# A change to a kernel

A Trainium2 kernel in raw Bass. Each change is traced through the code before it is run; then its result is given, and at the end why.

## The inputs

From the reference program:

~~~python
D_MODEL = 1024
BATCH = 1
SEQ = 256
DEPTH = 1
HEAD_DIM = 64
RWKV_HEADS = 12
RWKV_WIDTH = RWKV_HEADS * HEAD_DIM
DECAY_LORA = 64
ICLR_LORA = 64
GATE_LORA = 128
ATTN_GROUPS = ((128, 1), (512, 4), (2048, 16))
HEADS_PER_GROUP = 4
ATTN_HEADS = HEADS_PER_GROUP * len(ATTN_GROUPS)
ATTN_WIDTH = ATTN_HEADS * HEAD_DIM
ATTN_OUT_WIDTH = HEADS_PER_GROUP * HEAD_DIM
ATTN_BLOCK = 128
ROPE_THETA = 10000.0
D_FF = -(-8 * D_MODEL // (3 * 256)) * 256
SHIFT_WIDTH = 3 * RWKV_WIDTH + DECAY_LORA + ICLR_LORA + GATE_LORA
IN_WIDTH = SHIFT_WIDTH + 3 * ATTN_WIDTH + 2 * D_MODEL
NORM_EPS = 1e-6
GN_EPS = 64e-5
DEPTH_2 = 2
HEAD_DIM_2 = D_MODEL // 16
NSA_HEADS = 8
NSA_KV_GROUPS = 2
FOX_HEADS = 4
MOBA_HEADS = 4
MIX_WIDTH = (NSA_HEADS + FOX_HEADS + MOBA_HEADS) * HEAD_DIM_2
ROPE_DIM = HEAD_DIM_2 // 4
ROPE_THETA_2 = 500000.0
CMP_LEN = 32
CMP_STRIDE = 16
CMP_HIDDEN = 4 * HEAD_DIM_2
SLC_LEN = 64
SLC_TOPN = 8
WIN = 512
MOBA_BLOCK = 256
MOBA_TOPK = 3
QBLOCK = 128
def setup_inputs(seed=0):
    out = dict(first_inputs(seed))
    for name, value in second_inputs(seed + 1).items():
        if name != "x":
            out[name + "_2"] = value
    return out
def setup_inputs(seed=0):
    import zlib
    import numpy as np
    out = dict(_drawn_inputs(seed))
    spreads = {}
    factors = {'g_post_mix': 3.297,
     'w2': 8.0,
     'k_k': 3.583,
     'k_a': 2.856,
     'lnx_w': 4.956,
     'lnx_b': 8.0,
     'g_pre_ffn': 2.757,
     'g_post_ffn': 4.017,
     'norm_g_2': 3.259,
     'b_ada_2': 5.547,
     'fox_fbias_2': 64.0,
     'cmp_pos_2': 6.478}
    for name, (base, spread) in spreads.items():
        noise = np.random.default_rng([zlib.crc32(name.encode()), seed]).standard_normal(out[name].shape)
        drawn = base * np.exp(spread * noise) if base else spread * noise
        out[name] = __import__('jax').numpy.asarray(drawn.astype(out[name].dtype))
    for name, factor in factors.items():
        out[name] = (out[name] * factor).astype(out[name].dtype)
    return out
~~~

## The kernel

This version passes the check below. Parts that the changes do not touch are left out, as marked.

~~~python
import math
from contextlib import ExitStack
import numpy as np
import concourse.bass as bass
from concourse import mybir
F32 = mybir.dt.float32
F32R = mybir.dt.float32r
I32 = mybir.dt.int32
ACT = mybir.ActivationFunctionType
ALU = mybir.AluOpType
AX = mybir.AxisListType
P = 128
D = 1024
S = 256
NT = S // P
KD = D // P
# ... lines 17 to 19 left out
HD = 64
SCALE = HD ** -0.5
RW = 768
PAIRS = RW // P
# ... lines 24 to 53 left out
LAYER_AT, LAYER_N = columns(LAYER_WIDTHS)
IN2_WIDTHS = (512, 512, 512, 512, 512, 284)
IN2_AT = tuple(8 * sum(IN2_WIDTHS[:i]) for i in range(len(IN2_WIDTHS)))
def constants():
# ... lines 58 to 65 left out
    row, col = i[:, None], i[None, :]
# ... lines 67 to 117 left out
def rows_chunked(w):
    k, n = w.shape
    return np.ascontiguousarray(w.T.reshape(n // 512, 4, P, k).transpose(0, 2, 1, 3).reshape(n // 512, P, 4 * k))
def layout(inp):
# ... lines 122 to 130 left out
    layers = np.stack([np.concatenate([
        cols(g["b_ada_2"][l]), cols(g["norm_g_2"][l].reshape(-1)), np.broadcast_to(g["fox_fbias_2"][l][None], (P, 4)),
# ... lines 133 to 159 left out
    return {
        "const": const, "params": params, "layers": layers,
        "early": np.concatenate([np.concatenate([g["w2"][0], g["a2"][0]], 0), g["g2"][0], early], 1),
        "x": g["x"][0].reshape(NT, P, D).transpose(1, 0, 2).reshape(P, NT * D),
        "pos": g["positions_2"], "c": g["c"], "c_2": g["c_2"],
# ... lines 165 to 177 left out
G_GATES = G_MIX1 + 10
G_FFN1 = G_GATES + 8
# ... lines 180 to 183 left out
class Steps:
    def __init__(self, engine, sem):
        self.engine, self.sem, self.base, self.n = engine, sem, 0, 0
# ... lines 187 to 189 left out
    def settle(self):
        self.engine.wait_ge(self.sem, self.base + self.n)
# ... lines 192 to 195 left out
def build(nc, T, out):
    with ExitStack() as ctx:
# ... lines 198 to 205 left out
        hT = sb("hT", [P, KD, S])
        ring = sb("ring", [P, 2, SLOT])
        ring_down = sb("ring_down", [P, 2, 2 * D])
        scratch = sb("scratch", [P, 3072])
        act_t = scratch[:, 0:1024].rearrange("p (b k n) -> p b k n", b=2, k=2)
        silu = scratch[:, 1024:2048].rearrange("p (b n) -> p b n", b=2)
        fin = scratch[:, 2048:3072].rearrange("p (t n) -> p t n", t=2)
        row = sb("row", [P, D])
# ... lines 214 to 217 left out
        mod_gate = sb("mod_gate", [P, 3, KD])
        stat = sb("stat", [P, 48])
        cos2 = sb("cos2", [P, S])
        sin2 = sb("sin2", [P, S])
        raw = sb("raw", [P, 3, S + 2])
        pre = sb("pre", [P, 3, S])
        rot = sb("rot", [P, 2, S])
        now = sb("layer_now", [P, LAYER_N])
# ... lines 226 to 236 left out
        psum = ctx.enter_context(nc.psum_tensor("psum", [P, 8, 512], F32))
        bank = [psum[:, b, :] for b in range(8)]
        early = side = ring_down[:].rearrange("p b n -> p (b n)")
        lora = early[:, 0:2 * RW]
        def K(name, a=0, b=None):
            if name in EARLY_AT:
                at, w = EARLY_AT[name]
                return early[:, at + a:at + (w if b is None else b)]
            at, w = CONST_AT[name]
            return const[:, at + a:at + (w if b is None else b)]
        def PR(name, a=0, b=None):
            at, w = PARAM_AT[name]
            return params[:, at + a:at + (w if b is None else b)]
        def NOW(name, a=0, b=None):
            at, w = LAYER_AT[name]
            return now[:, at + a:at + (w if b is None else b)]
# ... lines 253 to 271 left out
        inv_ns = [a.rearrange("p (m n) -> p m n", m=8) for a in (inv_n, raw[:].rearrange("p a n -> p (a n)")[:, 0:512])]
# ... lines 273 to 278 left out
        sig, merged = arena[:, Z2:Z2 + 4096], arena[:, Z2 + 4096:Z2 + 6144]
# ... lines 280 to 282 left out
        cs = scratch[:, 0:512].rearrange("p (w n) -> p w n", w=2)
        decays = [a.rearrange("p (w c n) -> p w c n", w=2, c=4) for a in (scratch[:, 512:512 + 520], early[:, EARLY_N:EARLY_N + 520])]
        decay_inv = scratch[:, 1032:1544].rearrange("p (w n) -> p w n", w=2)
        kbuf = scratch[:, 1544:2056].rearrange("p (w n) -> p w n", w=2)
        bbuf = scratch[:, 2056:2568].rearrange("p (w n) -> p w n", w=2)
        pre_flat, rot_flat = pre[:].rearrange("p a n -> p (a n)"), rot[:].rearrange("p a n -> p (a n)")
        state = pre_flat[:, 0:384].rearrange("p (w c n) -> p w c n", w=2, c=3)
        trans = pre_flat[:, 384:640].rearrange("p (w c n) -> p w c n", w=2, c=2)
        krs = [[a.rearrange("p (h k n) -> p h k n", h=2, k=2) for a in pair]
# ... lines 292 to 297 stand in the diff
        (cm2, v2, gh, ghrep, kcmp, vblk, csm, cpt, f_pos, f_neg, g2sig, ftmp, cst, gt) = places(
            0, 4096, 1592, 64, 256, 16, 512, 256, 256, 256, 256, 48, 48, 64, P)
        o2 = arena[:, 12288:14336]
# ... lines 301 to 313 left out
        s_params, s_const, s_x, s_lora, s_layers, s_c, s_c2 = (sem(n + "_loaded") for n in ("params", "const", "x", "lora", "layers", "c", "c2"))
# ... lines 315 to 330 left out
        cm_full = sem("cm_full")
        cm_evac = sem("cm_evac")
# ... lines 333 to 417 left out
        gn_var = sem("gn_var")
        gn_ms = sem("gn_ms")
# ... lines 420 to 470 left out
        TG, _, _ = tiles(["sigmoid"] * 16, [sig[:, j * S:(j + 1) * S] for j in range(16)])
# ... lines 472 to 474 left out
        CM_G, CM_2 = len(T1), len(T1) + len(TG)
# ... lines 476 to 478 left out
        def since(base, k):
            return base + max(k, 0)
        def behind(base, k):
            return base + k if k > 0 else 0
# ... lines 483 to 494 left out
        NP = NU // 2
        LAST_OF_PAIR = {u[0]: i // 2 for i, u in enumerate(UNITS)}
        S_BANK, T_BANK, O_BANK = ((0, 1), (4, 5)), (7, 2), (3, 6)
# ... lines 498 to 500 left out
        def _(sp):
            sp.dma_start(params[:], T["params"]).then_inc(s_params, 16)
            released = [None, None]
            def load(g, src, release):
                if released[0]:
                    wait(sp, *released[0])
                n = src.shape[-1]
                sp.dma_start(ring[:, g % 2, 0:n], src).then_inc(slot_full[g % 2], 16)
                released[:] = [released[1], release]
            def ffn_split(g, f, done=None):
                up, dn = 2 * FC * f, FC * f
                def step(c, i=0):
                    sp.wait_ge(up_low, up + 2 * (c - 1) + 2 * i)
                    sp.dma_start(ring[:, (g + c) % 2], T["up"][FC * f + c + i]).then_inc(slot_full[(g + c) % 2], 16)
                    sp.wait_ge(dn_low, dn + c - 1 + i)
                    sp.dma_start(ring_down[:, c % 2], T["down"][FC * f + c + i]).then_inc(down_full[c % 2], 16)
                    if f < ADA_FFNS:
                        m = ADA_PER_FFN * f + c - 2
                        for q in range(4):
                            sp.wait_ge(apart_used, 32 + 4 * (m - 1) + q + 1 + 4 * i)
                            sp.dma_start(ada_slot[:, q], T["ada"][ADA1_CHUNKS + m + i, :, q * D:(q + 1) * D]).then_inc(apart_full[q], 16)
                for c in range(2):
                    load(g + c, T["up"][FC * f + c], (up_low, up + 2 * (c + 1)))
                wait(sp, down_done, FC * f)
                if done is not None:
                    sp.wait_ge(bank_full, done)
                for c in range(2):
                    sp.dma_start(ring_down[:, c], T["down"][FC * f + c]).then_inc(down_full[c], 16)
                with sp.Fori(0, FC - 3, 2) as i:
# ... lines 530 to 533 left out
            sp.dma_start(c_row, T["c"].broadcast_to([P, D])).then_inc(s_c, 16)
            load(0, T["ada"][0], (ada_used, 1))
            load(1, T["ada"][1], (ada_used, 2))
            sp.dma_start(x[:], T["x"].rearrange("p (t n) -> p t n", t=NT)).then_inc(s_x, 16)
            sp.dma_start(const[:], T["const"]).then_inc(s_const, 16)
            load(2, T["ada"][2], (ada_used, 3))
            load(3, T["ada"][3], (ada_used, 4))
            g = G_MIX1
            for c in range(8):
                load(g + c, T["in1"][c], (cm_full, 4 * (c + 1)))
                for s in range(4):
                    wait(sp, apart_used, 4 * c + s - 3)
                    sp.dma_start(ada_tile[:, s], T["ada"][FIRST + c, :, s * D:(s + 1) * D]).then_inc(apart_full[s], 16)
                if c == 2:
                    sp.dma_start(early[:, 0:EARLY_N], T["early"]).then_inc(s_lora, 16)
                    sp.dma_start(c2_row[:], T["c_2"].broadcast_to([P, D])).then_inc(s_c2, 16)
            load(g + 8, T["in1"][8], (tm_full, 2))
            load(g + 9, T["in1_v"], (tm_full, 4))
# ... lines 552 to 561 stand in the diff
            for c in range(2):
                load(g + 5 + c, T["w_a"][c], (ym_full, 8 + 4 * (c + 1)))
            load(g + 7, T["w_out"][0], (bank_full, 3))
            ffn_split(G_FFN1, 0, DONE_MIX1 + 4)
            for l in range(LAYERS):
# ... lines 567 to 569 left out
                for c, part in enumerate(IN2_ORDER):
                    a, w = IN2_AT[part], 8 * IN2_WIDTHS[part]
                    used = (cm_full, 48 + 16 * l + 4 * (part + 1)) if part < 4 else (tm_full, 4 + 4 * l + 2 * (part - 3))
                    load(g + c, T["in2"][l, :, a:a + w], used)
                    if c == 1:
                        sp.wait_ge(down_done, FC * (2 + 2 * l))
                        sp.dma_start(side, T["cmp1"][2 * l + 1]).then_inc(side_loaded, 16)
                        sp.wait_ge(apart_used, 32 + 4 * ADA_PER_FFN * (2 * l + 2))
                        sp.dma_start(cmp_side, T["cmp1"][2 * l]).then_inc(cmp_loaded, 16)
                sp.wait_ge(cmp_full, l + 1)
                sp.dma_start(side, T["w_out2"][2 * l + 1]).then_inc(side_loaded, 16)
                load(g + 6, T["w_out2"][2 * l], (bank_full, DONE_MIX2 + PER_LAYER_DONE * l + 3))
                sp.wait_ge(o_ready, 8 * (l + 1))
                sp.dma_start(now[:], T["layers"][l + 1]).then_inc(s_layers, 16)
                ffn_split(g + MIX2_CHUNKS, 2 + 2 * l, DONE_MIX2 + PER_LAYER_DONE * l + 4)
            sp.wait_ge(s_layers, 16 * (LAYERS + 1))
            for t in range(NT):
                sp.wait_ge(y_ready, t + 1)
                sp.dma_start(out[:, t], xn[:, t]).then_inc(s_out, 16)
            sp.wait_ge(s_out, 16 * NT)
        @block.tensor
        def _(pe):
            mm = pe.matmul
            def chunk(g, more=0):
                pe.wait_ge(slot_full[g % 2], full_count(g, more))
                return up_slot(g)
# ... lines 596 to 601 left out
            def gate_row(n, column, part=range(KD)):
                if part[0] == 0:
                    wait(pe, fin_read, 4 * n)
                for k in part:
                    last = mm(bank[2 + k // 4][:, (k % 4) * P:(k % 4 + 1) * P], column[:, k:k + 1].broadcast_to([P, P]), ident,
                              start=True, stop=True)
                if part[-1] == KD - 1:
                    last.then_inc(row_full, 1)
            def hand_over(n, column, mods, behind_ffn):
# ... lines 611 to 613 left out
                gate_row(n, column, range(6))
# ... lines 615 to 617 left out
                gate_row(n, column, range(6, KD))
# ... lines 619 to 621 left out
            def ffn_split(f, n):
                def up_first():
                    def block(h, terms, last_term=False):
                        for j in range(4):
                            dst = bank[4 + j // 2][:, (j % 2) * S:(j % 2 + 1) * S]
                            for k in range(4):
                                a, kt_ = slice(k * 512 + j * P, k * 512 + j * P + P), 4 * h + k
                                for n, (w, r) in enumerate(terms):
                                    last = mm(dst, w[:, h, a], r[:, kt_], start=(kt_ == 0 and j % 2 == 0 and n == 0 and not last_term and h == 0 and w is up_hi),
# ... lines 631 to 644 left out
                def up(c, i=0):
# ... lines 646 to 650 left out
                    for h in range(2):
                        pe.wait_ge(up_low, 2 * FC * f + 2 * c + h + 1 + 2 * i)
                        for j in range(4):
                            dst = bank[4 + 2 * (c % 2) + j // 2][:, (j % 2) * S:(j % 2 + 1) * S]
                            for k in range(4):
                                a, kt_ = slice(k * 512 + j * P, k * 512 + j * P + P), 4 * h + k
                                mm(dst, up_hi[:, h, a], h_hi[:, kt_], start=(kt_ == 0 and j % 2 == 0), stop=False, skip_group_check=True)
                                mm(dst, up_hi[:, h, a], h_lo[:, kt_], start=False, stop=False, skip_group_check=True)
                                last = mm(dst, up_lo[:, h, a], h_hi[:, kt_], start=False, stop=(kt_ == KD - 1), skip_group_check=True)
# ... lines 660 to 680 left out
                    down(1, i)
                    up(3, i)
                    down(2, i)
# ... lines 684 to 694 stand in the diff
                kind, q, r, _ = table[j]
                if r is None:
                    return
                pe.wait_ge(cm_evac, base + j + 1)
                wait(pe, rope_used, since(rbase, r - 1))
                mm(bank[6 + r % 2][:, 0:S], K(kind), raw[:, q % 3, 1:S + 1], start=True, stop=True).then_inc(rope_full, 1)
            def channel_major(g, table, base, rbase):
                for j in range(len(table)):
                    if j % 4 == 0:
                        w = chunk(g + j // 4)
                    tile(table, base, j, w)
                    if j:
                        rotate(table, base, rbase, j - 1)
                    if table is T1 and j == KK_SUMMED:
                        pe.wait_ge(sq_ready, 1)
                        for n in range(3):
                            last = mm(bank[n], K("blockones"), norm_kk[:, n * 512:(n + 1) * 512], start=True, stop=True)
                        last.then_inc(kn_full, 1)
                rotate(table, base, rbase, len(table) - 1)
            def token_half(w, width, b, t):
                for k in range(KD):
                    last = mm(bank[b][:, 0:width], hT[:, k, t * P:(t + 1) * P], w[:, k * width:(k + 1) * width],
                              start=(k == 0), stop=(k == KD - 1))
                last.then_inc(tm_full, 1)
            def token_major(g, width, banks):
                w = chunk(g)
                for t in range(NT):
                    token_half(w, width, banks[t], t)
            def project(g, lhs, sides):
                w0 = chunk(g)
                pe.wait_ge(side_loaded, 16 * sides)
                for t in range(NT):
                    for h, w in enumerate((w0, side)):
# ... lines 728 to 733 stand in the diff
                def qk(i):
                    wait(pe, s1_max, i)
                    for g, (tile, h, _) in enumerate(heads(i)):
                        q, k = qk1[h, tile * S:(tile + 1) * S], qk1[h, (6 + tile) * S:(7 + tile) * S]
                        mm(bank[4 + g][:, 0:P], q[:, 0:P], k[:, 0:P], start=True, stop=True)
                        last = mm(bank[4 + g][:, P:P + S], q[:, P:S], k, start=True, stop=True)
                    last.then_inc(s1_full, 1)
                pe.wait_ge(cm_out, Q1)
# ... lines 742 to 747 stand in the diff
                    for g in range(3):
                        b = bank[(7, 2, 1)[g]]
                        for n in range(3):
                            last = pe.transpose(b[:, n * P:(n + 1) * P], p1[:, i % 2, g, n * P:(n + 1) * P], ident)
# ... lines 752 to 757 stand in the diff
                    for g, (_, _, vc) in enumerate(heads(i)):
                        mm(dst, v1[:, 0, vc:vc + HD], pt1[:, g, 0:S], start=(g == 0), stop=False, skip_group_check=True)
# ... lines 760 to 765 stand in the diff
                for w in range(PAIRS):
                    wait(pe, lr_ready, w - 1)
                    b0, b1 = bank[4 + 2 * (w % 2)], bank[5 + 2 * (w % 2)]
                    c = slice(w * P, (w + 1) * P)
                    mm(b0[:, 0:S], lora[0:64, c], shifted[0:64, 18 * S:19 * S], start=True, stop=True)
# ... lines 771 to 776 stand in the diff
                    w, u, kr = 2 * ps + lp, 4 * ps + n, krs[ps % 2][n // 2]
                    pe.wait_ge(pool_prep, w + 1)
                    pe.wait_ge(dve_prep, w + 1)
                    wait(pe, tr_ready, u)
# ... lines 781 to 808 left out
                def levels(ps):
                    for j in range(len(LEVELS)):
# ... lines 811 to 821 left out
                        if ps < PAIRS // 2 - 1 and j >= 3:
# ... lines 823 to 852 left out
                def tail(ps):
# ... lines 854 to 861 left out
                    if ps < PAIRS // 2 - 1:
# ... lines 863 to 866 left out
                    for kind in range(3):
                        for lp in range(2):
                            for c, z, t in ((0, 0, None), (1, 0, 128), (2, 128, 256)):
                                for e in range(2):
# ... lines 871 to 873 left out
                                    dst = b[:, z + lp * HD:z + (lp + 1) * HD]
                                    if kind == 0:
                                        mm(dst, kp, vv, start=(lp == 0 and c < 2), stop=False, skip_group_check=True)
                                    elif kind == 1:
                                        mm(dst, bp, nw[rows, m, 0:HD], start=False, stop=True, skip_group_check=True)
                                    elif t is not None:
                                        last = mm(b[:, t + lp * HD:t + (lp + 1) * HD], nw[rows, m, HD:P], bp, start=False, stop=True, skip_group_check=True)
                    last.then_inc(zt_full, 1)
                    if ps < PAIRS // 2 - 1:
# ... lines 883 to 899 left out
                                at = (2 * lp + c // 2) * C
                                last = mm(bank[2 + c % 2][half(e), at:at + C], state[half(e), lp, c - 1], krp[lp][half(e), c // 2, 1, half(c % 2)],
                                          start=False, stop=True, skip_group_check=True)
# ... lines 903 to 908 stand in the diff
                pe.wait_ge(pass_done, PAIRS // 2)
# ... lines 910 to 919 stand in the diff
                for n in range(16):
                    if n >= 8 and n % 4 == 0:
                        w = chunk(G_GATES + 5 + (n - 8) // 4)
                    if n == 8:
                        pe.wait_ge(gn_ready, PAIRS)
# ... lines 925 to 932 left out
            def mixer2(l):
                n = 3 + 3 * l
                g = G_LAYER + PER_LAYER * l + FC
                base, qbase, rbase, U = CM_2 + 16 * l, Q1 + Q2 * l, R1 + R2 * l, NP * l
                wait_ht(n)
                def tiles_of(part, w, *js):
                    for j in js:
                        tile(T2, base, j, w)
                        if j % 4:
                            rotate(T2, base, rbase, j - 1)
                w = chunk(g + IN2_ORDER.index(0))
                tiles_of(0, w, 0, 1, 2, 3)
                w = chunk(g + IN2_ORDER.index(4))
                token_half(w, 512, 4, 0)
                rotate(T2, base, rbase, 3)
# ... lines 948 to 953 left out
                w = chunk(g + IN2_ORDER.index(5))
# ... lines 955 to 967 left out
                w = chunk(g + IN2_ORDER.index(1))
# ... lines 969 to 987 left out
                w = chunk(g + IN2_ORDER.index(2))
                tiles_of(2, w, 8)
                rotate(T2, base, rbase, 7)
# ... lines 991 to 1000 left out
                w = chunk(g + IN2_ORDER.index(3))
# ... lines 1002 to 1007 left out
                def qk(p):
# ... lines 1009 to 1011 left out
                    if p == 1:
                        pe.wait_ge(cm_evac, base + 16)
# ... lines 1014 to 1017 left out
                    for qs, ks, at in ((slice(0, P), slice(0, P), 0), (slice(P, S), slice(0, S), P)):
                        width = ks.stop - ks.start
                        both = [(bank[S_BANK[p % 2][u[1]]][:, at:at + width], half(u[1]), u) for u in UNITS[2 * p:2 * p + 2]]
                        for dst, h, (_, _, qt, ktile, _, _, fox) in both:
                            last = mm(dst, cm2[h, qt * S:(qt + 1) * S][:, qs], cm2[h, ktile * S:(ktile + 1) * S][:, ks],
                                      start=True, stop=(fox is None), skip_group_check=True)
                        if both[0][2][6] is not None:
                            for dst, h, u in both:
                                pick = K("fox_row", u[6], u[6] + 1)[h]
                                mm(dst, pick.broadcast_to([HD, P]), f_neg[h, ks], start=False, stop=False, skip_group_check=True)
                            for dst, h, u in both:
                                pick = K("fox_row", u[6], u[6] + 1)[h]
                                last = mm(dst, f_pos[h, qs], pick.broadcast_to([HD, width]), start=False, stop=True, skip_group_check=True)
# ... lines 1031 to 1039 left out
                def pv(p):
# ... lines 1041 to 1043 left out
                    dst = bank[O_BANK[pair % 2]]
                    if first:
                        wait(pe, o_ready, behind(8 * l, pair - 1))
                        if gate is not None:
                            pe.wait_ge(cpt_ready, l + 1)
                            for e in range(2):
                                mm(dst[half(e), 0:S], vblk[:, pair + 4 * e], cpt, start=True, stop=False, skip_group_check=True)
                    for e in range(2):
                        pe.wait_ge(t_ready[e], U + p + 1)
                    for a, b, t in ((0, S, 0), (P, S, 1)):
                        for e in range(2):
                            u, vc = (2 * p + e) % 4, UNITS[2 * p + e][4]
                            src = pt[:, u, 0:S] if t == 0 else pt[:, u, S:S + P]
                            last = mm(dst[half(e), a:b], v2[:, t, vc:vc + HD], src, start=(first and gate is None and t == 0), stop=(final and t == 1),
                                      skip_group_check=True)
                    last.then_inc(pv_full, 1)
                for i in range(NP + 3):
                    if i < NP:
                        qk(i)
                    if i == 0:
                        rotate(T2, base, rbase, 15)
# ... lines 1065 to 1077 left out
            channel_major(G_MIX1, T1, 0, 0)
            pe.wait_ge(kn_clamped, 1)
            token_major(G_MIX1 + 8, 512, (0, 1))
# ... lines 1081 to 1089 stand in the diff
            project(G_GATES + 7, lambda k, t: merged[:, k * S + t * P:k * S + (t + 1) * P], 1)
            hand_over(1, mod_gate[:, 1], 2, False)
            ffn_split(0, 1)
            for l in range(LAYERS):
                hand_over(2 + 3 * l, mod_gate[:, 0], 3 + 2 * l, True)
                ffn_split(1 + 2 * l, 2 + 3 * l)
                hand_over(3 + 3 * l, mod_gate[:, 1], 4 + 2 * l, True)
                mixer2(l)
                hand_over(4 + 3 * l, mod_gate[:, 2], 4 + 2 * l, False)
                ffn_split(2 + 2 * l, 4 + 3 * l)
            gate_row(8, PR("final_g"))
        @block.scalar
        def _(act):
            f = F = act.activation
            def to_row(n):
                act.wait_ge(row_full, n + 1)
                f(row[:], psum[:, 2:4, :].rearrange("p b n -> p (b n)"), ACT.Copy).then_inc(row_ready, 1)
            def high_up(f, g, c, h, i=0):
# ... lines 1108 to 1110 left out
                F(up_hi[:, h], ring[:, (g + c) % 2, h * 2048:(h + 1) * 2048], ACT.Copy).then_inc(up_high, 1)
            def high_down(f, c, i=0):
# ... lines 1113 to 1117 left out
                F(up_hi[:, 1] if c == FC - 1 else dn_hi, ring_down[:, c % 2], ACT.Copy).then_inc(dn_high, 1)
            def ffn_split(f, g, following=None):
                def one(c, i=0):
                    if c < FC - 1:
                        high_up(f, g, c + 1, 0, i)
                    elif following is not None:
# ... lines 1124 to 1137 left out
            def norm(n, sub, mods=None, rows=True, split_of=None):
# ... lines 1139 to 1154 left out
                def modulated(dst, t):
                    for k in range(4):
                        last = f(dst[:, k, t * P:(t + 1) * P], bank[6 + t][:, k * P:(k + 1) * P], ACT.Identity,
                                 bias=mod[:, 24 * sub + k:24 * sub + k + 1], scale=mod_scale[:, sub, k:k + 1])
                    return last
                for t in range(NT):
                    act.wait_ge(ht_full, 4 * n + 2 * t + 1)
                    last = modulated(hT if split_of is None else h_hi, t)
                last.then_inc(ht_act, 1)
                if split_of is not None:
                    high_up(*split_of, 0, 1)
                    for t in range(NT):
                        modulated(hT, t).then_inc(ht_plain, 1)
                if n:
                    to_row(n)
            def channel_major(table, base, qbase, part=range(64)):
                for j, (kind, q, _, dest) in enumerate(table):
                    if j not in part:
                        continue
                    act.wait_ge(cm_full, base + j + 1)
                    if q is not None:
                        wait(act, cm_out, since(qbase, q - 2))
                        dest = raw[:, q % 3, 1:S + 1]
                    f(dest, bank[4 + j % 2][:, 0:S], ACT.Sigmoid if kind == "sigmoid" else ACT.Copy).then_inc(cm_evac, 1)
                    if table is T1 and j == KK_ROOT:
                        act.wait_ge(kn_clamped, 1)
                        f(norm_kk, norm_kk, ACT.Sqrt).then_inc(kn_sqrt, 1)
            def rms_of_output(n, done, downs=None):
                f(stat[:, 31:32], K("ones", 0, 1), ACT.Sqrt)
                for t in range(NT):
                    for j in (2 * t, 2 * t + 1):
                        if j == 3 and downs is not None:
                            act.wait_ge(down_done, downs)
                        else:
                            act.wait_ge(bank_full, done + j + 1)
                        f(xn_flat[:, j * 512:(j + 1) * 512], bank[j], ACT.Square, accum_out=stat[:, 8 + j:9 + j]).then_inc(fss_ready, 1)
# ... lines 1191 to 1196 stand in the diff
                    c = 2 * (i % 2)
                    for q, (a, b) in enumerate(((0, P), (P, 384))):
                        last = f(p1[:, i % 2, :, a:b], p1[:, i % 2, :, a:b], ACT.Exp, bias=nb[:, c + q:c + q + 1], scale=SCALE,
                                 accum_out=rs[:, c + q:c + q + 1])
                    last.then_inc(s1_exp, 1)
                exps(0)
# ... lines 1203 to 1208 stand in the diff
            def rwkv():
# ... lines 1210 to 1216 stand in the diff
                    f(sgw[:, c], b0[:, 0:S], ACT.Sigmoid, bias=PR("w0", w, w + 1))
                    f(iclr[:, c], b1[:, 0:S], ACT.Sigmoid, bias=PR("a0", w, w + 1))
                    f(gate1[:, c], b0[:, S:2 * S], ACT.Copy).then_inc(lr_ready, 1)
# ... lines 1220 to 1225 left out
                def turned(ps, n):
                    act.wait_ge(tr_full, 4 * ps + n + 1)
                    f(vkbs[ps % 2][:, n].rearrange("p k n -> p (k n)"), bank[6][:, 0:384], ACT.Copy)
                    f(avks[ps % 2][:, 2 * n:2 * n + 2, HD:P], bank[6][:, 384:512].rearrange("p (e n) -> p e n", e=2), ACT.Copy).then_inc(tr_ready, 1)
# ... lines 1230 to 1239 stand in the diff
                        for lp in range(2):
                            q = (ps * len(LEVELS) + j) * 2 + lp
                            act.wait_ge(w_full, q + 1)
                            wait(act, p_full, q - 1)
                            f(inv_w[:, 4 * lp:4 * lp + 4].rearrange("p m n -> p (m n)"), bank[lp][:, 0:S], ACT.Copy).then_inc(w_ready, 1)
# ... lines 1245 to 1250 left out
                    for lp in range(2):
                        act.wait_ge(nw_full, 2 * ps + lp + 1)
                        f(nw[:, 4 * lp:4 * lp + 4].rearrange("p m n -> p (m n)"), bank[lp], ACT.Copy, scale=-1.0).then_inc(nw_ready, 1)
# ... lines 1254 to 1256 left out
                    for step, z in ((0, 0), (1, 128)):
                        act.wait_ge(m_full, 2 * ps + step + 1)
                        f(state[:, :, step + 1], bank[1 - step][:, z:z + 128].rearrange("p (w n) -> p w n", w=2), ACT.Copy).then_inc(m_ready, 1)
# ... lines 1260 to 1265 stand in the diff
                base, qbase, U = CM_2 + 16 * l, Q1 + Q2 * l, NP * l
                channel_major(T2, base, qbase, range(0, 4))
                for i, (c0, c1) in enumerate(((0, 512), (512, 796))):
                    for t in range(NT):
                        act.wait_ge(tm_full, 4 + 4 * l + 2 * i + t + 1)
                        f(v2[:, t, c0:c1], bank[4 + 2 * i + t][:, 0:c1 - c0], ACT.Copy).then_inc(tm_ready, 1)
# ... lines 1272 to 1279 left out
                channel_major(T2, base, qbase, range(4, 11))
                act.wait_ge(cs_sub, l + 1)
                f(csm, csm, ACT.Exp, scale=SCALE).then_inc(cs_exp, 1)
                channel_major(T2, base, qbase, range(11, 14))
                act.wait_ge(cst_full, l + 1)
                f(cpt, bank[0][:, 0:S], ACT.Copy).then_inc(cpt_ready, 1)
                channel_major(T2, base, qbase, range(14, 16))
                for i in range(NP + 4):
# ... lines 1288 to 1295 left out
                    if 2 <= i < NP + 2:
# ... lines 1297 to 1299 left out
                        f(pt[:, (2 * p + 1) % 4], bank[T_BANK[1]][:, 0:384], ACT.Copy).then_inc(t_ready[1], 1)
                    for pair, p in LAST_OF_PAIR.items():
                        if p + 4 == i:
                            act.wait_ge(pv_full, U + p + 1)
                            f(o2[:, pair * S:(pair + 1) * S], bank[O_BANK[pair % 2]][:, 0:S], ACT.Copy).then_inc(o_ready, 1)
# ... lines 1305 to 1309 left out
            channel_major(T1, 0, 0)
            for i in range(4):
                act.wait_ge(tm_full, i + 1)
                a, b = ((0, 512), (512, 768))[i // 2]
                f(v1[:, i % 2, a:b], bank[i][:, 0:b - a], ACT.Copy).then_inc(tm_ready, 1)
            act.wait_ge(s_c2, 16)
            f(c2_row[:], c2_row[:], ACT.Silu).then_inc(c_ready, 1)
# ... lines 1317 to 1323 stand in the diff
            act.wait_ge(ym_full, 16)
            high_up(0, G_FFN1, 0, 0)
            rms_of_output(0, DONE_MIX1)
# ... lines 1327 to 1341 left out
        def _(dve):
            v = Steps(dve, dve_step)
            tt, ts, stt = dve.tensor_tensor, dve.tensor_scalar, dve.scalar_tensor_tensor
            mod3 = mod[:].rearrange("p (s j k) -> p s j k", s=3, j=3)
            def angles():
                turn_hi = 6.28125
# ... lines 1348 to 1353 stand in the diff
                v(ts(ang, posf, K("inv_freq2"), None, ALU.mult))
                v.settle()
                for dst, quarter in ((sin2, 0.0), (cos2, 0.25)):
# ... lines 1357 to 1368 left out
                    last = ts(dst[:], posf, math.pi, -math.pi, ALU.min, ALU.max)
# ... lines 1370 to 1393 left out
            def ffn_split(f, g, n, mods, following=None):
# ... lines 1395 to 1416 left out
                tt(h_lo[:, 4:8], hT[:, 4:8], h_hi[:, 4:8].bitcast(F32), ALU.subtract).then_inc(h_low_last, 1)
# ... lines 1418 to 1423 left out
                if mods is not None:
                    mods()
                if following is not None:
# ... lines 1427 to 1436 left out
            def modulate(n, sub, split):
                def modulated(dst, t):
                    for k in range(4, 8):
                        last = ts(dst[:, k, t * P:(t + 1) * P], bank[t][:, (k - 4) * P:(k - 3) * P], mod_scale[:, sub, k:k + 1],
                                  mod[:, 24 * sub + k:24 * sub + k + 1], ALU.mult, ALU.add)
                    return last
                for t in range(NT):
                    dve.wait_ge(ht_full, 4 * n + 2 * t + 2)
                    last = modulated(h_hi if split else hT, t)
                last.then_inc(ht_dve, 1)
                if split:
                    modulated(hT, 0)
                    v(modulated(hT, 1))
                    for t in range(NT):
                        c = slice(t * P, (t + 1) * P)
                        dve.wait_ge(ht_plain, 2 * split_index(n) + t + 1)
                        tt(h_lo[:, 0:4, c], hT[:, 0:4, c], h_hi[:, 0:4, c].bitcast(F32), ALU.subtract).then_inc(h_low, 1)
            def quarter(n, j, done, rms, downs=None):
                if j == 3 and downs is not None:
# ... lines 1456 to 1460 left out
                r = row[:, (j % 2) * 512:(j % 2 + 1) * 512]
# ... lines 1462 to 1466 left out
                if j % 2:
                    dve.wait_ge(fin_read, 4 * n + j + 1)
                    dve.wait_ge(x_ready, 4 * n + j)
                    dst = x[:, j // 2, 512:D]
                    tt(dst, dst, fin[:, 1], ALU.add).then_inc(x_ready, 1)
# ... lines 1472 to 1477 left out
            def hand_over(n, done, rms, sub, split, downs=None):
# ... lines 1479 to 1487 left out
                if downs is None:
                    normed(n + 1, 0)
                quarter(n, 3, done, rms, downs)
                if downs is not None:
                    normed(n + 1, 0)
                mean_square(n + 1, 1)
                if sub is None:
# ... lines 1495 to 1497 left out
            def kk_norms(j):
                if j == KK_SCALED:
                    dve.wait_ge(cm_out, 12)
                    for w in range(PAIRS):
# ... lines 1502 to 1510 left out
            def channel_major(table, base, qbase, rbase, part=range(64)):
                for j, (kind, q, r, dest) in enumerate(table):
                    if j not in part:
                        continue
                    if kind == "shift":
                        dve.wait_ge(cm_pre, q + 1)
                        stt(dest, pre[:, q % 3], PR("mu", j, j + 1), raw[:, q % 3, 1:S + 1], ALU.mult, ALU.add).then_inc(cm_out, 1)
                    elif r is not None:
                        sin = K("sin1") if kind == "rope1" else sin2[:]
                        if kind == "rope2":
                            dve.wait_ge(trig_ready, 1)
                        dve.wait_ge(rope_full, rbase + r + 1)
                        tt(rot[:, r % 2], bank[6 + r % 2][:, 0:S], sin, ALU.mult).then_inc(rope_used, 1)
                        dve.wait_ge(rope_used, rbase + r + 1)
                        dve.wait_ge(cm_pre, qbase + q + 1)
                        tt(dest, rot[:, r % 2], pre[:, q % 3], ALU.add).then_inc(cm_out, 1)
                    if table is T1:
                        ada_beside(j)
                        kk_norms(j)
            def masked_max(dst, scores, mask, out):
                return dve.tensor_tensor_reduce(out=dst, in0=scores, in1=mask, scale=1.0, scalar=-3e38, op0=ALU.add, op1=ALU.max, accum_out=out)
# ... lines 1532 to 1556 left out
            def rwkv():
# ... lines 1558 to 1578 left out
                def products(ps, lp):
# ... lines 1580 to 1582 left out
                    tt(by_chunk(kbuf[:, lp]), by_chunk(kt[:, lp]), decay[:, lp, :, C:C + 1].broadcast_to([P, 4, C]), ALU.mult).then_inc(dve_prep, 1)
# ... lines 1584 to 1653 left out
                dve.wait_ge(gn_var, 1)
                ts(sq, psum[:, 5:8].rearrange("p b n -> p (b n)"), 1.0 / HD, GN_EPS, ALU.mult, ALU.add).then_inc(gn_ms, 1)
# ... lines 1656 to 1664 left out
            def merge():
                dve.wait_ge(cm_evac, CM_G + 16)
                for n in range(16):
                    dve.wait_ge(ym_full, n + 1)
                    if n < 8:
                        tt(merged[:, n * S:(n + 1) * S], bank[4 + n % 2][:, 0:S], sig[:, (8 + n) * S:(9 + n) * S], ALU.mult).then_inc(ym_read, 1)
                    else:
                        j = n - 8
                        wait(dve, ym_ready, j - 1)
                        tt(ytmp[:, n % 2], bank[4 + n % 2][:, 0:S], sig[:, j * S:(j + 1) * S], ALU.mult).then_inc(ym_read, 1)
            def mod_first(l):
                dve.wait_ge(sums_kept, ADA_PER_FFN * (2 * l + 1))
                dve.wait_ge(s_layers, 16 * (l + 1))
# ... lines 1678 to 1680 left out
                ts(mod_gate[:, 0], mod3[:, 0, 2], 0.5, None, ALU.mult).then_inc(mod_ready, 1)
                dve.wait_ge(mod_ready, 3 + 2 * l)
            def mod_rest(l):
# ... lines 1684 to 1688 left out
                dve.tensor_copy(mod_gate[:, 1], mod3[:, 1, 2]).then_inc(mod_ready, 1)
                dve.wait_ge(mod_ready, 4 + 2 * l)
            def mixer2(l):
                base, qbase, rbase, U = CM_2 + 16 * l, Q1 + Q2 * l, R1 + R2 * l, NP * l
                channel_major(T2, base, qbase, rbase, range(0, 4))
                dve.wait_ge(swap_full, l + 1)
                dve.wait_ge(cm_evac, base + 2)
                dve.wait_ge(pool_zb, 1)
                for i in range(2):
                    for par in range(2):
                        h = half(par)
                        for g in range(2):
                            z = cm2[h, i * S:(i + 1) * S] if g == par else bank[i][h, 0:S]
                            pos = NOW("cmp_pos", 16 * i, 16 * i + 16)[h]
# ... lines 1703 to 1754 left out
                tt(csm3, csm3, cst[:, 0:16].unsqueeze(2).broadcast_to([P, 16, 16]), ALU.subtract).then_inc(cs_sub, 1)
# ... lines 1756 to 1766 left out
                tt(csm3, csm3, cst[:, 48:64].unsqueeze(2).broadcast_to([P, 16, 16]), ALU.mult).then_inc(cs_prob, 1)
# ... lines 1768 to 1814 left out
            tt(mod_gate[:, 0:2], mod3[:, 0:2, 2], PR("g_post").rearrange("p (s k) -> p s k", s=2), ALU.mult).then_inc(mod_ready, 1)
# ... lines 1816 to 1839 left out
            for t in range(NT):
# ... lines 1841 to 1843 left out
                stt(xn[:, t], x[:, t], stat[:, 6 + t:7 + t], row[:], ALU.mult, ALU.mult).then_inc(y_ready, 1)
        @block.gpsimd
        def _(pool):
            g = Steps(pool, pool_step)
            tt, ts = pool.tensor_tensor, pool.tensor_scalar
            def channel_major(table, base, qbase):
                for j, (kind, q, _, _) in enumerate(table):
                    if q is None:
                        continue
                    pool.wait_ge(cm_evac, base + j + 1)
                    wait(pool, cm_out, since(qbase, q - 2))
                    if kind == "shift":
                        tt(pre[:, q % 3], raw[:, q % 3, 0:S], raw[:, q % 3, 1:S + 1], ALU.subtract).then_inc(cm_pre, 1)
                    else:
                        if kind == "rope2":
                            pool.wait_ge(trig_ready, 1)
                        cos = K("cos1") if kind == "rope1" else cos2[:]
                        tt(pre[:, q % 3], raw[:, q % 3, 1:S + 1], cos, ALU.mult).then_inc(cm_pre, 1)
                    if table is T1 and j == KK_SQUARED:
                        pool.wait_ge(kk0_ready, 1)
                        tt(norm_kk, kk, kk, ALU.mult).then_inc(sq_ready, 1)
                    if table is T1 and j == KK_DONE:
                        pool.wait_ge(kn_rec, 3)
                        tt(kk, kk, norm_kk, ALU.mult).then_inc(kk_ready, 1)
# ... lines 1868 to 1878 left out
            def rwkv():
# ... lines 1880 to 1895 left out
                def carried(ps, lp):
                    decay = decays[ps % 2]
                    g.settle()
                    tt(by_chunk(bbuf[:, lp]), by_chunk(bt[:, lp]), decay[:, lp, :, C:C + 1].broadcast_to([P, 4, C]), ALU.mult).then_inc(pool_prep, 1)
                def first_y(ps, n):
# ... lines 1901 to 1904 left out
                    tt(y, y, K("ident_stack").unsqueeze(1).broadcast_to([P, 2, C]), ALU.add).then_inc(y0_ready, 1)
# ... lines 1906 to 1946 left out
            pool.memset(raw[:], 0.0).then_inc(raw_zero, 1)
# ... lines 1948 to 1972 left out
def program(nc, arrays):
    T = {n: nc.dram_tensor(f"in_{n}", a.shape, mybir.dt.from_np(a.dtype), kind="ExternalInput").ap() for n, a in arrays.items()}
# ... lines 1975 to 1984 left out
~~~

## The check

Each version is built for the chip and then run in the instruction-level simulator with its race detector on. The run must end, and the outputs must be finite and agree with the reference within bounds. A version can fail by a data race, a semaphore race, a deadlock, NaN or inf, wrong values, a read of memory that it has not written, or a refusal by the build. The simulator fills memory that was never written with NaN and refuses most reads of bytes that still belong to an earlier tile.

## Change 1, to the kernel above

~~~diff
--- before.py
+++ after.py
@@ -292,6 +292,8 @@
                for pair in ((kr0[:, 0:512], kr0[:, 512:1024]), (xn_flat[:, 1536:2048], rot_flat))]
         ada_tile = arena[:, 18304:22400].rearrange("p (b n) -> p b n", b=4)
         c_row = arena[:, 22400:23424]
+        raw_all = raw[:].rearrange("p a n -> p (a n)")
+        gate_raw = [row[:, j * S:(j + 1) * S] for j in range(4)] + [cos2[:], sin2[:], raw_all[:, 512:512 + S], scratch[:, 2568:2568 + S]]
         ada_slot = arena[:, 19712:23808].rearrange("p (b n) -> p b n", b=4)
         posf, ang, turns, pos_i = places(20000, S, S, S, S)
         pos_i = pos_i.bitcast(I32)
@@ -552,10 +554,9 @@
             g = G_GATES
             for c in range(4):
                 load(g + c, T["gates1"][c], (cm_full, 32 + 4 * (c + 1)))
-                if c == 1:
-                    sp.wait_ge(gn_var, 1)
-                    sp.dma_start(pos_i, T["pos"].broadcast_to([P, S])).then_inc(s_lora, 16)
-                    sp.dma_start(now[:], T["layers"][0]).then_inc(s_layers, 16)
+            sp.wait_ge(gn_var, 1)
+            sp.dma_start(pos_i, T["pos"].broadcast_to([P, S])).then_inc(s_lora, 16)
+            sp.dma_start(now[:], T["layers"][0]).then_inc(s_layers, 16)
             load(g + 4, T["w_b"], (ym_full, 8))
             sp.wait_ge(pass_done, PAIRS // 2)
             sp.dma_start(side, T["w_out"][1]).then_inc(side_loaded, 16)
@@ -684,11 +685,11 @@
                 up(FC - 1)
                 down(FC - 2)
                 down(FC - 1)
-            def tile(table, base, j, w):
+            def tile(table, base, j, w, dst=None):
                 wait(pe, cm_evac, since(base, j - 1))
                 n = j % 4
                 for k in range(KD):
-                    last = mm(bank[4 + j % 2][:, 0:S], w[:, k * 512 + n * P:k * 512 + n * P + P], hT[:, k, :],
+                    last = mm(bank[4 + j % 2][:, 0:S] if dst is None else dst, w[:, k * 512 + n * P:k * 512 + n * P + P], hT[:, k, :],
                               start=(k == 0), stop=(k == KD - 1))
                 last.then_inc(cm_full, 1)
             def rotate(table, base, rbase, j):
@@ -728,6 +729,10 @@
                         for k in range(KD):
                             last = mm(bank[2 * t + h], lhs(k, t), w[:, k * 512:(k + 1) * 512], start=(k == 0), stop=(k == KD - 1))
                         last.then_inc(bank_full, 1)
+            def early_gate(j):
+                if j % 4 == 0:
+                    early_gate.w = chunk(G_GATES + j // 4)
+                tile(TG, CM_G, j, early_gate.w, bank[0][:, (j % 2) * S:(j % 2 + 1) * S])
             def attention1():
                 def heads(i):
                     return [((4 * g + i) // 2, half(i % 2), (4 * g + i) * HD) for g in range(3)]
@@ -742,6 +747,8 @@
                 pe.wait_ge(tm_ready, 4)
                 qk(0)
                 qk(1)
+                early_gate(0)
+                early_gate(1)
                 for i in range(4):
                     pe.wait_ge(s1_prob, i + 1)
                     wait(pe, s1_tr, 3 * i)
@@ -752,6 +759,8 @@
                         last.then_inc(s1_t, 1)
                     if i < 2:
                         qk(i + 2)
+                    if i == 2:
+                        early_gate(2)
                     pe.wait_ge(s1_tr, 3 * i + 3)
                     dst = bank[3][half(i % 2), (i // 2) * S:(i // 2 + 1) * S]
                     wait(pe, s1_o, i)
@@ -760,6 +769,7 @@
                         last = mm(dst[:, P:S], v1[:, 1, vc:vc + HD], pt1[:, g, S:S + P], start=False, stop=(g == 2), skip_group_check=True)
                     last.then_inc(s1_pv, 1)
             def rwkv():
+                early_gate(3)
                 pe.wait_ge(lr_in, 1)
                 pe.wait_ge(s1_o, 4)
                 pe.wait_ge(s_lora, 16)
@@ -771,6 +781,8 @@
                     mm(b1[:, 0:S], lora[64:128, c], shifted[64:128, 18 * S:19 * S], start=True, stop=True)
                     mm(b0[:, S:2 * S], lora[:, RW + w * P:RW + (w + 1) * P], shifted[:, 19 * S:20 * S],
                        start=True, stop=True).then_inc(lr_full, 1)
+                    if w % 2:
+                        early_gate(4 + w // 2)
                 pe.wait_ge(lr_ready, PAIRS)
                 def unit(ps, n):
                     lp, h = n // 2, n % 2
@@ -903,6 +915,9 @@
                     last.then_inc(yc_full, 1)
                 for n in range(4):
                     unit(0, n)
+                    if n == 1:
+                        early_gate(7)
+                pe.wait_ge(cm_evac, CM_G + 8)
                 for ps in range(PAIRS // 2):
                     levels(ps)
                     tail(ps)
@@ -910,10 +925,18 @@
                 for n in range(3):
                     last = mm(bank[n], K("blockones"), ymix[:, n * 512:(n + 1) * 512], start=True, stop=True)
                 last.then_inc(gn_mu, 1)
+                w = chunk(G_GATES + 2)
+                tile(TG, CM_G, 8, w)
                 pe.wait_ge(gn_sq, 1)
                 for n in range(3):
                     last = mm(bank[5 + n], K("blockones"), sq[:, n * 512:(n + 1) * 512], start=True, stop=True)
                 last.then_inc(gn_var, 1)
+                gate_row(0, mod_gate[:, 0])
+                pe.wait_ge(gn_ms, 1)
+                for j in range(9, 16):
+                    if j == 12:
+                        w = chunk(G_GATES + 3)
+                    tile(TG, CM_G, j, w)
             def merge():
                 w = chunk(G_GATES + 4)
                 pe.wait_ge(cm_evac, CM_G + 16)
@@ -1081,9 +1104,6 @@
             token_major(G_MIX1 + 9, 256, (2, 3))
             attention1()
             rwkv()
-            pe.wait_ge(gn_ms, 1)
-            gate_row(0, mod_gate[:, 0])
-            channel_major(G_GATES, TG, CM_G, 0)
             merge()
             pe.wait_ge(ym_ready, 8)
             pe.wait_ge(row_ready, 1)
@@ -1191,6 +1211,9 @@
                     act.wait_ge(fss_ready, 4 * n + 2 * t + 2)
                     act.wait_ge(fms_ready, 2 * n + t + 1)
                     f(stat[:, 14 + t:15 + t], stat[:, 9 + 2 * t:10 + 2 * t], ACT.Sqrt, bias=stat[:, 12 + t:13 + t], scale=1.0 / D).then_inc(fsd_ready, 1)
+            def early_gate(j):
+                act.wait_ge(cm_full, CM_G + j + 1)
+                f(gate_raw[j], bank[0][:, (j % 2) * S:(j % 2 + 1) * S], ACT.Copy).then_inc(cm_evac, 1)
             def attention1():
                 def exps(i):
                     act.wait_ge(s1_max, i + 1)
@@ -1203,6 +1226,11 @@
                 for i in range(4):
                     if i < 3:
                         exps(i + 1)
+                    if i == 0:
+                        early_gate(0)
+                        early_gate(1)
+                    if i == 2:
+                        early_gate(2)
                     act.wait_ge(s1_pv, i + 1)
                     c = slice((i // 2) * S, (i // 2 + 1) * S)
                     f(o1[half(i % 2), c], bank[3][half(i % 2), c], ACT.Copy).then_inc(s1_o, 1)
@@ -1210,7 +1238,8 @@
                 act.wait_ge(cm_out, SHIFT_TILES)
                 f(shifted[0:64, 18 * S:19 * S], shifted[0:64, 18 * S:19 * S], ACT.Tanh)
                 f(shifted[:, 19 * S:20 * S], shifted[:, 19 * S:20 * S], ACT.Sigmoid).then_inc(lr_in, 1)
-                for w in range(PAIRS):
+                early_gate(3)
+                def low_rank(w):
                     act.wait_ge(lr_full, w + 1)
                     b0, b1 = bank[4 + 2 * (w % 2)], bank[5 + 2 * (w % 2)]
                     c = slice(w * S, (w + 1) * S)
@@ -1230,10 +1259,19 @@
                 def av(ps):
                     act.wait_ge(av_full, ps + 1)
                     f(avks[ps % 2][:, :, 0:HD], bank[6].rearrange("p (m n) -> p m n", m=8), ACT.Copy).then_inc(av_ready, 1)
+                for w in range(2):
+                    low_rank(w)
                 for lp in range(2):
                     decays_of(0, lp)
+                early_gate(4)
+                for w in range(2, PAIRS):
+                    low_rank(w)
+                    if w % 2:
+                        early_gate(4 + w // 2)
                 for n in range(4):
                     turned(0, n)
+                    if n == 1:
+                        early_gate(7)
                 for ps in range(PAIRS // 2):
                     beside = ps < PAIRS // 2 - 1
                     for j in range(len(LEVELS)):
@@ -1260,6 +1298,9 @@
                     act.wait_ge(yc_full, ps + 1)
                     f(ymix[:, ps * 512:(ps + 1) * 512].rearrange("p (w r n) -> p r w n", r=2, n=C),
                       psum[:, 2:4, 0:S].rearrange("p r (w n) -> p r w n", n=C), ACT.Copy).then_inc(pass_done, 1)
+                for j in range(8):
+                    f(sig[:, j * S:(j + 1) * S], gate_raw[j], ACT.Sigmoid)
+                channel_major(TG, CM_G, 0, (8,))
                 act.wait_ge(gn_ms, 1)
                 f(sq, sq, ACT.Sqrt).then_inc(gn_sd, 1)
             def mixer2(l):
@@ -1317,7 +1358,7 @@
             attention1()
             rwkv()
             to_row(0)
-            channel_major(TG, CM_G, 0)
+            channel_major(TG, CM_G, 0, range(9, 16))
             act.wait_ge(ang_ready, 1)
             f(sin2[:], sin2[:], ACT.Sin)
             f(cos2[:], cos2[:], ACT.Sin).then_inc(trig_ready, 1)
@@ -1348,6 +1389,7 @@
                 turn_lo = 2 * math.pi - turn_hi
                 magic = 1.5 * 2.0 ** 23
                 dve.wait_ge(s_lora, 32)
+                dve.wait_ge(cm_evac, CM_G + 9)
                 m = turns
                 v(dve.tensor_copy(posf, pos_i))
                 v.settle()
~~~

### Trace

1. Hunks in order.
 - Names: `gate_raw`, eight 256-column places: four in `row`, then `cos2`, `sin2`, raw columns 512:768, `scratch[:, 2568:2824]`.
 - SP: the `gn_var` wait and the two loads move behind all four gate loads.
 - PE `tile`: takes an optional `dst`.
 - PE `early_gate(j)`: puts TG tile j in `bank[0]`, half j%2. Calls: 0 and 1 after `qk(1)`, 2 in trip i=2, 3 opening rwkv, 4/5/6 after low-rank w=1/3/5, 7 after unit 1; then a wait on `cm_evac`.
 - PE tail: tile 8 after `gn_mu`; `gate_row` and tiles 9 to 15 after `gn_var`; the main-line trio goes.
 - ACT: a copy of bank 0 into `gate_raw[j]`, at matching points; the low-rank loop is split around `decays_of`; sigmoids of eight gates and tile 8 precede `gn_ms`; 9 to 15 come after `to_row(0)`.
 - DVE `angles`: waits `cm_evac` at CM_G+9.

2. Slots and SP. `CM_G = len(T1)`, and the load releases `(cm_full, 32 + 4 * (c + 1))` fix it at 32. Gate loads 0 and 1 are released by `tm_full` 2 and 4, both before `attention1`. Load 2 needs `cm_full` 36 (tile 3), and load 3 needs 40 (tile 7). PE issues tile 8 after `chunk(G_GATES + 2)`, so load 2 comes in time; load 3 comes before tile 12. The moved `gn_var` wait sits behind loads whose releases PE meets earlier (tile 7 before the levels). No cycle: SP's part closes.

3. Engine order and deadlock. PE tile j waits `since(base, j - 1)`, that is `cm_evac` >= 32 + max(j-1, 0). Tile 0 and tile 1 need 32, tile 2 needs 33, tile 4 needs 35, tile 7 needs 38. ACT's copy 0 stands after `exps(1)`, which needs `s1_max` 2 from `qk(1)`, issued before the tiles. Copy 4 stands between low-rank 1 and 2; PE issues tile 4 after w=1, before w=2. Copy 5 follows low-rank 3; PE issues tile 5 after w=3. Copy 7 follows `turned(0, 1)`, and tile 7 follows unit 1. Each consumer has its producer ahead, as far as the printed lines go.

4. `tile` in bank 0: is an alternation of halves enough? Formerly the destination was `bank[4 + j % 2]`, so waiting only for copy j-2 was right: tile j and copy j-1 were in different banks. The new `dst` is `bank[0][:, (j % 2) * S:(j % 2 + 1) * S]`, so tile j and copy j-1 sit in one 2 KiB bank, on all 128 partitions. The Trainium skill's PSUM page says that a TensorE write and a ScalarE read on one bank and quadrant at once collide even at disjoint columns, that hardware does not arbitrate, and that PSUM is to be guarded by bank and quadrant. So each tile j needs copy j-1 ordered ahead of it by some other edge.

5. Trips by hand.
 - j=1: PE issues `early_gate(0)` and `early_gate(1)` back to back. Tile 1's only new wait is `cm_evac` >= 32, already met by T1. Once tile 0's last matmul raises `cm_full` to 33, ACT's `act.wait_ge(cm_full, CM_G + j + 1)` passes for copy 0. Nothing makes copy 0 wait for tile 1. ACT is first held by `exps(1)`, which depends on DVE's maxima, not on tile 1. Unordered, on one bank.
 - j=2: PE reaches it after `wait(pe, s1_o, i)` at i=1, so `s1_o` >= 1, raised by ACT after copy 1. Ordered.
 - j=3: PE's trip i=3 waits `s1_o` >= 3, raised after copy 2. Ordered.
 - j=4: PE issues it after w=1, having waited `lr_in`, `s1_o` 4 and `lr_ready` up to w-1 = 0. ACT copies gate 3 after it raises `lr_in`. Tile 4 waits only `cm_evac` 35, meaning copies 0 to 2. Unordered with copy 3.
 - j=5: PE at w=3 has waited `lr_ready` 2, raised by low-rank 1. ACT then runs `decays_of(0, 0)`, `decays_of(0, 1)` and only then copy 4. Tile 5 waits `cm_evac` 36, copies 0 to 3. After `lr_ready` 2 PE has only three low-rank matmuls before tile 5's eight, and ACT has its decays before copy 4: the two can well fall together.
 - j=6: w=5 has waited `lr_ready` 4, raised by low-rank 3, before copy 5. Tile 6 waits `cm_evac` 37, copies 0 to 4. Unordered with copy 5.
 - j=7: the printed lines do wait `lr_ready` 6, raised after copy 5 but before copy 6. Tile 7 waits 38. Unit 0 and 1 waits are partly left out.

6. Could has_written damage values instead? Tile 1 starts with `start=True`, clearing bits over the whole bank, but tile 0's group is complete and its data stays. Numerically, then, a finished half survives. The harm is the collision only.

7. Bank 0 against other users. `qk` uses 4 and 5, transposes 7, 2, 1, `pv` 3, low-rank 4 to 7. `token_major`'s bank 0 is behind `pe.wait_ge(tm_ready, 4)`. Levels use banks 0 and 1 behind `pe.wait_ge(cm_evac, CM_G + 8)`. Unit's banks are left out.

8. `gate_raw` lifetimes. `to_row(0)` writes `row` after the sigmoids on the same engine; same-engine overlap aside, `row_full` comes from `gate_row`. `cos2` and `sin2` are rewritten behind the new `dve.wait_ge(cm_evac, CM_G + 9)`, whose increment is copy 8, after the sigmoids in strict FIFO. Scratch 2568 starts where `bbuf` ends. Raw 512:768 starts where `inv_ns` ends; the zero column it overwrites is read only by the "shift" tiles of T1. The region under `sig` during the group norm is laid out in left-out lines.

9. Tail. Tile 8 goes to bank 4; `gn_var`'s matmuls go to banks 5 to 7. Tile 9 goes to bank 5 behind `pe.wait_ge(gn_ms, 1)`, DVE's read of 5:8. `gate_row` writes banks 2 and 3, and bank 2 held means; it follows `gn_sq`, whose producer is left out. The write of `mod_gate` before `gate_row` is likewise in an unseen order.

10. Weighing. Deadlock and slot counts close. The certain structural fault is that tile j keeps a two-bank wait (j-1) while both halves now share bank 0, leaving pairs (1, copy 0), (4, copy 3), (5, copy 4) and (6, copy 5) unordered. The first met is tile 1 with copy 0; the likeliest to overlap in time is tile 5 with copy 4. The remaining doubt is whether the detector judges these by ordering or by the simulated overlap, since columns are disjoint. The forecast is a PSUM bank conflict between TensorE and ScalarE on bank 0.

Verdict before the run: it fails with a data race (chance of passing: 27 in 100).

### Result

The version failed with a data race.

~~~text
PsumBankConflict: PSUM bank conflict (core 0): Activation READ(psum) and the earlier PE WRITE(psum) both use PSUM bank 0, partitions 0-31, and nothing orders them: the earlier instruction is PE instruction #347 and engine Activation is only synchronized with PE instructions through #339.
Prior Instruction I-1224 :  PE Matmult out=[dt.float32@psum_set+256:[[4096, 128], [1, 256]]] in=[dt.float32@hT_set+1792:[[2048, 128], [1, 256]], dt.float32@ring_set+3712:[[8192, 128], [1, 128]]] start_tensor_calc=False stop_tensor_calc=True tile_size=(128, 128) tile_position=(0, 0)  update:S[cm_full]++1
Current Instruction I-7980 : ACT Activation wait:S[cm_full]>=33 out=[dt.float32@row_set:[[1024, 128], [1, 256]]] in=[dt.float32@psum_set:[[4096, 128], [1, 256]], 0, 1, 0] func=ActivationFunctionType.Copy  update:S[cm_evac]++1
~~~

## Trying a fix

Steps 4 and 5, first pair. PE #347 is tile 1, writing `psum` +256; ACT's `cm_full` >= 33 read is copy 0, ordered only after #339, tile 0's last matmul. Bank 0 needs copy j-1 awaited; one wait in `tile` also mends j=4, 5 and 6.

~~~diff
--- before.py
+++ after.py
@@ -687,5 +687,5 @@
                 down(FC - 1)
             def tile(table, base, j, w, dst=None):
-                wait(pe, cm_evac, since(base, j - 1))
+                wait(pe, cm_evac, since(base, j - 1 if dst is None else j))
                 n = j % 4
                 for k in range(KD):
@@ -749,5 +749,4 @@
                 qk(1)
                 early_gate(0)
-                early_gate(1)
                 for i in range(4):
                     pe.wait_ge(s1_prob, i + 1)
@@ -760,6 +759,6 @@
                     if i < 2:
                         qk(i + 2)
-                    if i == 2:
-                        early_gate(2)
+                    if i in (0, 2):
+                        early_gate(1 + i // 2)
                     pe.wait_ge(s1_tr, 3 * i + 3)
                     dst = bank[3][half(i % 2), (i // 2) * S:(i // 2 + 1) * S]
~~~

Each tile in bank 0 now waits for every earlier gate copy. Tile 1 moves behind `qk(2)`, which already needs `s1_max` 2, so waiting for copy 0 behind `exps(1)` closes no cycle there. Tile 5 waits for copy 4, which PE's w=4 needs anyway through `lr_ready` 3. Remaining risks are left-out lines: the producers behind `decays_of`, the banks of the units, the region under `sig`, and `gate_row` before `gn_ms`. They keep the odds near even. Chance of passing: 60 in 100.

The patched version failed with a data race.

~~~text
RaceCondition: Single-core race (core 0)
WRITE(row) without proper synchronization with prior op READ(row) which is Activation instruction #179, but this WRITE is only synchronized with Activation instructions through #178.
Prior Instruction I-8220 : ACT Activation out=[dt.float32@arena_set+10240:[[24064, 128], [1, 256]]] in=[dt.float32@row_set:[[1024, 128], [1, 256]], 0, 1, 0] func=ActivationFunctionType.Sigmoid 
Current Instruction I-8233 : ACT Activation wait:S[row_full]>=1 out=[dt.float32@row_set:[[1024, 128], [1, 1024]]] in=[dt.float32@psum_set+1024:[[4096, 128], [1, 1024]], 0, 1, 0] func=ActivationFunctionType.Copy  update:S[row_ready]++1
~~~

### A second try, on top of the first

The bank 0 report is gone and a fault it hid now shows. The prior instruction, ACT #179, reads `row` at column 0 and writes 256 columns of `arena`: the sigmoid of `gate_raw[0]`. The current one is `to_row(0)`, writing all 1024 columns of `row` after `row_full` >= 1. PE raises that from `gate_row`, whose chain back to ACT ends at #178, likely the last `pass_done` copy. The change's sigmoid loop increments nothing; step 8's same-engine order is not accepted as completion. A repair must make ACT wait for those reads. Tile 8's copy follows all eight sigmoids and raises `cm_evac` to `CM_G + 9`, so a wait there covers all four quarters of `row`. DVE already uses that count for `cos2` and `sin2`, and `merge` waits for `CM_G + 16`.

~~~diff
--- before.py
+++ after.py
@@ -1357,4 +1357,5 @@
             attention1()
             rwkv()
+            act.wait_ge(cm_evac, CM_G + 9)
             to_row(0)
             channel_major(TG, CM_G, 0, range(9, 16))
~~~

ACT issues tile 8's copy before this wait, and PE issued tile 8 before `gn_var`, so the count of `CM_G + 9` arrives without anything later; no cycle forms and no increment is added. The four sigmoid reads of `row` are then complete before the overwrite. What remains is the tail not yet reached: tiles 9 to 15, the moved loads and later owners of `scratch` and `raw`, which printed waits appear to order. Chance of passing: 77 in 100.

The patched version passed the check.

The patched version passes, so no order on `bank[0]` or `row` is still missing for the check; it was not run on a chip. The wait in `tile` closes a gap that a chip could meet. The wait before `to_row(0)` gives the order that the check asks for between two ScalarE instructions; no run here shows that a chip's in-order ScalarE queue would let the later write overtake the earlier read. The patch gives up the overlap of a bank 0 tile with the previous copy, and tile 1's place before trip 0's transposes. That move was not tested alone. The second wait could also stand in PE before `gate_row(0, mod_gate[:, 0])`. The printed lines bear out the link to `pass_done`: the copy that raises it stands directly before the sigmoid loop, and PE waits for `pass_done` before `gn_mu`.

## Why change 1 failed

In the first kernel `bank[4 + j % 2]` put neighbouring tiles in two banks, so `since(base, j - 1)` was enough. The deciding rule is in the message and on the PSUM page of the Trainium skill: a TensorE write and a ScalarE read in one bank and quadrant conflict, disjoint columns included. On a chip an overlap raises error 1004 and can corrupt the read; whether this pair overlaps in time is not run.

The second fault has another rule: between two ScalarE activations, the check takes program order alone as no proof that the earlier read is complete. To pass it, a write over the same bytes needs a semaphore wait, direct or through another engine, that covers the read, or an explicit drain of the engine between the two. Before the change `row` held no gate values, so `to_row(0)` had no such reads to wait for.

The trace in hindsight. The forecast was right. Step 7 is false in one detail: `bank[4 + g]` with three heads makes `qk` use banks 4, 5 and 6, not only 4 and 5; none is bank 0, so the outcome is the same. Steps 4 and 5 decided it.

Step 10's doubt is settled: the check judges by ordering, columns 0:256 against 256:512. The pairs (4, copy 3), (5, copy 4) and (6, copy 5) recount as unordered. The first run stopped before them, and the patched version orders them.

Step 5 left j=7 open, yet the printed `wait(pe, tr_ready, u)` in unit 1 needs `turned(0, 0)`, which follows copy 6, so it was ordered.

Step 8 set "same-engine overlap aside" for `row`. The second run showed that this was a fault of its own: the sigmoids' reads had to be waited for before `to_row(0)`. Steps 8 and 9 rest in part on left-out lines.

To carry over. When a double-buffered PSUM destination is moved from two banks into two halves of one bank on the same quadrants, recheck each wait that counted on two banks: the next TensorE write and the previous reader need an order between them, whatever the columns. When a buffer is borrowed by compute instructions, its owner's next write needs an order behind the borrower's last read, through semaphores or, on the same engine, an explicit drain; the check asks for such an order even on the same engine.
